# A change to a kernel

A Trainium2 kernel in raw Bass. Each change is traced through the code before it is run; then its result is given, and at the end why.

## The inputs

From the reference program:

~~~python
D_MODEL = 1024
BATCH = 1
SEQ = 512
DEPTH = 2
PLE_DIM = 256
HEAD_DIM = 64
SB_WIDTH = D_MODEL // 4
SB_HEADS = SB_WIDTH // HEAD_DIM
MLA_WIDTH = D_MODEL // 2
MLA_HEADS = MLA_WIDTH // HEAD_DIM
MLA_NOPE_DIM = 64
MLA_ROPE_DIM = 32
MLA_V_DIM = HEAD_DIM
MLA_Q_RANK = 384
MLA_KV_RANK = 256
CONV_WIDTH = D_MODEL // 4
CONV_K = 3
MIX_WIDTH = SB_WIDTH + MLA_WIDTH + CONV_WIDTH
IN_SIZES = (SB_WIDTH, SB_WIDTH, SB_WIDTH,
            MLA_Q_RANK, MLA_KV_RANK, MLA_ROPE_DIM,
            CONV_WIDTH, CONV_WIDTH, CONV_WIDTH)
IN_WIDTH = sum(IN_SIZES)
D_FF = 2816
Q_BLOCK = 128
ROPE_BASE = 10000.0
EPS = 1e-6
NEG_INF = -1e30
N_HEADS_A = 12
N_KV_A = 4
IDX_HEADS = 8
IDX_DIM = 64
IDX_ROPE_DIM = 32
TOPK_MAX = 256
DIL_PATTERNS = ((128, 1), (512, 4), (2048, 16))
HEADS_PER_DIL = 4
N_MEM_HEADS = 4
MEM_TOKENS = 256
D_FF_2 = ((8 * D_MODEL // 3 + 255) // 256) * 256
BLK = 128
ROPE_THETA = 10000.0
NEG = -1e30
A_IN = sum(A_SIZES)
B_IN = sum(B_SIZES)
def setup_inputs(seed=0):
    out = dict(first_inputs(seed))
    for name, value in second_inputs(seed + 1).items():
        if name != "x":
            out[name + "_2"] = value
    return out
def setup_inputs(seed=0):
    import zlib
    import numpy as np
    out = dict(_drawn_inputs(seed))
    spreads = {}
    factors = {'g_mla_q': 6.565,
     'g_mla_kv': 4.512,
     'g_ple_pre': 3.488,
     'l0_norm_mix_2': 7.922,
     'l0_norm_mem_2': 8.0,
     'l0_norm_ffn_2': 7.766,
     'l1_norm_mix_2': 8.0,
     'l1_norm_mem_2': 22.373,
     'l1_norm_ffn_2': 21.551}
    for name, (base, spread) in spreads.items():
        noise = np.random.default_rng([zlib.crc32(name.encode()), seed]).standard_normal(out[name].shape)
        drawn = base * np.exp(spread * noise) if base else spread * noise
        out[name] = __import__('jax').numpy.asarray(drawn.astype(out[name].dtype))
    for name, factor in factors.items():
        out[name] = (out[name] * factor).astype(out[name].dtype)
    return out
~~~

## The kernel

This version passes the check below. Parts that the changes do not touch are left out, as marked.

~~~python
from contextlib import ExitStack, contextmanager
import numpy as np
import concourse.bass as bass
from concourse import mybir
P = 128
D, S, DEPTH = 1024, 512, 2
KD = D // P
QB = S // P
PLE = 256
HD = 64
FF = 2816
KF = FF // P
QR, KVR = 384, 256
KQ, KKV = QR // P, KVR // P
MH, NOPE, ROPE = 8, 64, 32
MQ = NOPE + ROPE
SBH = 4
MEM = 256
# ... lines 19 to 23 left out
NEG = -1e30
TAKEN = -3e38
# ... lines 26 to 36 left out
NV = V_CONV + 6
W_FFN0, W_MIX1, W_FFN1, W_FINAL, W_MEM0, W_MEM1, W_FIRST = range(0, 56, 8)
W_INV = 56
# ... lines 40 to 48 stand in the diff
TWO_PI = 2.0 * np.pi
PI_A = float(np.float32(6.28125))
PI_B = float(int((TWO_PI - PI_A) * 2 ** 20) / 2 ** 20)
PI_C = float(TWO_PI - PI_A - PI_B)
ROUND = 12582912.0
class Counts:
# ... lines 55 to 59 left out
        for i, per in self.loops:
# ... lines 61 to 63 left out
    def full(self, s, k=1):
        self.items[s.name] = self.items.get(s.name, 0) + k
        return self._value(s) + self.credit.get(s.name, 0)
    def room(self, s, k=1):
        self.items[s.name] = self.items.get(s.name, 0) + k
        return self._value(s)
    def now(self, s):
        return self._value(s) + self.credit.get(s.name, 0)
# ... lines 72 to 74 left out
        key = (str(self.e.engine), self.calls)
# ... lines 76 to 81 left out
        per = {s: v - before.get(s, 0) for s, v in self.items.items()}
# ... lines 83 to 85 left out
def program(nc, A, trips):
    ctx = ExitStack()
    at = [-(-nc.sbuf_base // 32) * 32]
# ... lines 89 to 93 left out
    def sb(name, shape, dt=F32, offset=None):
        n = int(np.prod(shape[1:])) * (2 if dt == BF16 else 4)
        o = region(-(-n // 32) * 32) if offset is None else offset
        return nc.alloc_sbuf_tensor_at(name, list(shape), dt, offset=o)
    KB = 1024
    X = sb("X", [P, KD, S])
    HHo, HLo = region(16 * KB), region(16 * KB)
    HH = sb("HH", [P, KD, S], F32R, offset=HHo)
    HL = sb("HL", [P, KD, S], F32R, offset=HLo)
# ... lines 103 to 106 left out
    SQo = region(4 * KB)
    SQ = sb("SQ", [P, 2, S], offset=SQo)
    To = region(4 * KB)
    T = sb("T", [P, 2, S], offset=To)
    MRAW = sb("MRAW", [P, NM], offset=To)
    Yo = region(16 * KB)
    Y = sb("Y", [P, KD, S], offset=Yo)
    GS, US = Y[:, 0:2], Y[:, 2:4]
    cf = sb("cf", [P, NC_F])
    mb = sb("mb", [P, NM], BF16)
    identb = sb("identb", [P, P], BF16)
# ... lines 118 to 125 stand in the diff
    ar = region(88 * KB)
    slot_at += [ar + 72 * KB, ar + 80 * KB]
    raw = [sb(f"raw{j}", [P, TILES * P], offset=o) for j, o in enumerate(slot_at)]
    WL = [sb(f"WL{j}", [P, TILES * P], F32R, offset=o) for j, o in enumerate(slot_at)]
    WH = [sb(f"WH{j}", [P, TILES * P], F32R, offset=o + 4 * KB) for j, o in enumerate(slot_at)]
    HIDH = sb("HIDH", [P, KF, S], F32R, offset=ar)
    HIDL = sb("HIDL", [P, KF, S], F32R, offset=ar + KF * 2 * KB)
    PROJ = sb("PROJ", [P, 20, S], offset=ar)
    QM = sb("QM", [P, MH, S], offset=ar + 40 * KB)
    tabF = sb("tabF", [P, 2, S], offset=ar + 40 * KB)
    tabI = sb("tabI", [P, 2, S], offset=ar + 44 * KB)
# ... lines 137 to 140 left out
    NH = sb("NH", [P, KD, MEM], F32R, offset=ar + 56 * KB)
    NL = sb("NL", [P, KD, MEM], F32R, offset=ar + 64 * KB)
    KVM = sb("KVM", [P, 4, MEM], offset=ar + 72 * KB)
# ... lines 144 to 151 stand in the diff
        OH["mem_" + kind], OL["mem_" + kind] = OH[kind], OL[kind]
    PH = sb("PH", [P, 2, S], F32R, offset=HHo + 12 * KB)
    PL = sb("PL", [P, 2, S], F32R, offset=HLo + 12 * KB)
# ... lines 155 to 160 stand in the diff
    SBL = sb("SBL", [P, 10 * P], offset=Yo + 6 * KB)
    SBW = sb("SBW", [P, 10 * P], offset=Yo + 11 * KB)
    POSI = sb("POSI", [P, S], I32, offset=HLo)
# ... lines 164 to 167 left out
    PA, PB, PC, PD = (ctx.enter_context(nc.psum_tensor(f"ps{x}", [P, 2, S], F32)) for x in "ABCD")
    MS_Y, MS_X = PD[:, 0], PD[:, 1]
    credit = {}
    def sem(name, start=0):
        credit[name] = start
        return ctx.enter_context(nc.semaphore(name))
# ... lines 174 to 194 left out
    pj_done = sem("pj_done", 2)
    vt_ready, vt_done = sem("vt_ready"), sem("vt_done", 2)
    z_ready, zl_ready, zsp_ready, e_ready, w_ready = map(sem, ("z_ready", "zl_ready", "zsp_ready", "e_ready", "w_ready"))
    sbo_ready = sem("sbo_ready")
    cv_ready = sem("cv_ready")
    oh_ready, ol_ready = sem("oh_ready"), sem("ol_ready")
# ... lines 201 to 203 left out
    rot_ready, rot_done = sem("rot_ready"), sem("rot_done", 2)
    s_ready, nm_ready, p_exp, p_norm, pt_ready, pv_done = map(sem, ("s_ready", "nm_ready", "p_exp", "p_norm", "pt_ready", "pv_done"))
    pt_done = sem("pt_done", 2)
    key_shared = sem("key_shared")
# ... lines 208 to 213 stand in the diff
    pos_in, tab_saved = sem("pos_in"), sem("tab_saved")
    tab_arg, tab_ok = sem("tab_arg"), sem("tab_ok")
    out_done = sem("out_done")
    saved = {k: nc.dram_tensor(f"table_{k}", (P, 2, S), F32, kind="Internal").ap() for k in "FI"}
    ident, tri, onen = cf[:, C_ID:C_ID + P], cf[:, C_TRI:C_TRI + P], cf[:, C_ONEN:C_ONEN + P]
# ... lines 219 to 221 left out
    C_CONV, C_SQ, C_SK, C_SV, C_CQ, C_KR = 0, 8, 10, 12, 14, 19
    def mla_rows():
        for c in range(MH // 2):
            for b in range(QB):
                for h in (2 * c, 2 * c + 1):
                    n = (b + 1) * P
                    q = QM[0:MQ, h, b * P:(b + 1) * P]
                    yield h, q, [(PROJ[0:MQ, h, 0:n], mb[:, M_CAUSAL:M_CAUSAL + P], b * P, 0, n)], \
                        [VTM[:, j, h * HD:(h + 1) * HD] for j in range(b + 1)], slice(b * P, (b + 1) * P)
    def dsa_rows():
        for c in range(6):
            for b in range(QB):
                for half in range(2):
                    r = slice(64 * half, 64 * half + 64)
                    kv = 2 * (c // 3) + half
                    n = (b + 1) * P
# ... lines 238 to 255 stand in the diff
                for h in (2 * c, 2 * c + 1):
                    r = slice(64 * (h % 2), 64 * (h % 2) + 64)
                    yield h, PROJ[r, first_q + h // 2, b * P:(b + 1) * P], \
                        [(KVM[r, h // 2, :], None, 0, 0, MEM)], \
                        [values[:, j, h * HD:(h + 1) * HD] for j in range(MB)], slice(b * P, (b + 1) * P)
    CHUNKS = {"dsa": [10, 11, 12, 13, 14, 15] + list(range(10)) + [16, 17], "dil": list(range(IN_DIL))}
    QUERIES = {"dsa": [0, 1, 2, 3, 4, 5, 16, 17], "dil": [0, 1, 6, 7, 12, 13, 18, 19]}
# ... lines 263 to 287 stand in the diff
    def row_width(row):
        return max(seg[-2] + seg[-1] for seg in row[2])
    def groups(blocks):
        return [(g, min(4, blocks - g)) for g in range(0, blocks, 4)]
    def pairs_of(which):
        rows = RAN[which]()
# ... lines 294 to 302 left out
    def v_list(which):
        if which == "sb":
            return [([PROJ[:, C_SV + c, b * P:(b + 1) * P] for b in range(QB)], VT[:, 0, :, c * P:(c + 1) * P]) for c in range(2)]
        if which == "mla":
            return [([PROJ[:, C_SV + c, b * P:(b + 1) * P] for b in range(QB)], VTM[:, :, c * P:(c + 1) * P]) for c in range(4)]
        if which == "dsa":
            return [([PROJ[:, 8 + c, b * P:(b + 1) * P] for b in range(QB)], VT[:, 0, :, c * P:(c + 1) * P]) for c in range(2)]
        if which in ("mem_dsa", "mem_dil"):
            return [([KVM[:, 2 + c, b * P:(b + 1) * P] for b in range(MB)], VMEM[which[4:]][:, :, c * P:(c + 1) * P]) for c in range(2)]
        out = [([PROJ[:, 4 + c, b * P:(b + 1) * P] for b in range(QB)], VT[:, 0, :, c * P:(c + 1) * P]) for c in range(2)]
        for g in (1, 2):
            out += [([PROJ[:, 6 * g + 4 + c, b::QB] for b in range(QB)], VT[:, g, :, c * P:(c + 1) * P]) for c in range(2)]
        return out
# ... lines 316 to 324 left out
    block = ctx.enter_context(nc.Block())
# ... lines 326 to 329 left out
        def load(j, lag):
            v = n.room(piece_used)
            sp.wait_ge(piece_used, v + (AHEAD - lag))
            sp.dma_start(raw[j][:], A["w"][bass.ds(v - 1, 1)].rearrange("a p n -> p (a n)")).then_inc(landed[j], 16)
# ... lines 334 to 379 left out
        def ring(pieces, tiles=TILES):
# ... lines 381 to 384 left out
        def rounds(pieces, tiles=TILES):
# ... lines 386 to 423 left out
    def _(pe):
# ... lines 425 to 431 left out
        def piece(slot, out, hi, lo, tiles, start=True, stop=True, cols=(0, P), first_tile=0, done=piece_used):
# ... lines 433 to 552 left out
        def project_mix():
# ... lines 554 to 558 left out
            with n.loop((IN_A - 6) // 4):
                for p in range(4):
                    pe.wait_ge(pj_done, n.room(pj_done))
                    whole(PA[:, p % 2])
        def project_gates():
            first_pair((PC[:, 0], PC[:, 1]))
            mean_square_x()
            pe.wait_ge(em_done, n.now(em_done))
            for g in range(2, KD):
                if g >= 4:
                    pe.wait_ge(pj_done, n.now(pj_done) + g - 1)
                whole(PA[:, g % 2], RING + g - 2 if g < 4 else None)
            n.room(pj_done, KD)
        def to_tokens(which):
# ... lines 573 to 584 stand in the diff
        def stick_breaking_and_latent_heads():
            def z(u):
                h, b = SB_UNITS[u]
# ... lines 588 to 591 left out
                pe.matmul(sb_bank(b)[:, 0:P], identb[:], mb[:, M_STRICT:M_STRICT + P], start=False, stop=True).then_inc(z_ready, 1)
            def r(u):
                h, b = SB_UNITS[u]
                pe.wait_ge(zsp_ready, n.full(zsp_ready))
                for k in range(b, QB):
                    o = sb_bank(b)[:, (k - b) * P:]
                    mm = pe.matmul(o, tri if k == b else onen, SBL[:, sb_at(k):sb_at(k) + sb_w(k)], start=False,
                                   stop=k == QB - 1, skip_group_check=True)
                mm.then_inc(e_ready, 1)
            def pv(h):
                pe.wait_ge(w_ready, w_base + QB * (h + 1))
                for b in range(QB):
                    o = PD[64 * (h % 2):64 * (h % 2) + 64, h // 2, b * P:S]
                    mm = pe.matmul(o, VT[:, 0, b, h * HD:(h + 1) * HD], SBW[:, sb_at(b):sb_at(b) + sb_w(b)],
# ... lines 606 to 630 left out
        def turn(which):
            pe.wait_ge(vt_done, n.now(vt_done))
            pe.wait_ge(pt_done, n.now(pt_done))
            rotate(rope_list(which))
        def rotate(ropes):
# ... lines 636 to 641 stand in the diff
            pe.wait_ge(rot_done, n.now(rot_done))
            pe.wait_ge(vt_done, n.now(vt_done))
            pe.wait_ge(ol_ready, n.now(ol_ready))
# ... lines 645 to 651 stand in the diff
                    for x, (h, q, segs, values, cols) in enumerate(pairs[j]):
                        qa, key, mask, at_mask, at_key, w = (q, *segs[s]) if q is not None else segs[s]
                        mm = pe.matmul(score_bank(which, 2 * j + x)[:, at_key:at_key + w], qa, key, start=at_key % S == 0,
                                       stop=mask is None, skip_group_check=True)
                for x, (h, q, segs, values, cols) in enumerate(pairs[j]):
                    for seg in segs:
                        mask, at_mask = seg[-4], seg[-3]
                        if mask is not None:
                            mm = pe.matmul(score_bank(which, 2 * j + x)[:, at_mask:at_mask + mask.shape[-1]], identb[:], mask,
                                           start=False, stop=True, skip_group_check=True)
                mm.then_inc(s_ready, 1)
            def turn_pair(j):
                nonlocal turns
                pe.wait_ge(p_norm, n.full(p_norm, 2))
                blocks = [probs(which, 2 * j + x)[:, b * P:(b + 1) * P] for x in range(2) for b in range(len(pairs[j][x][3]))]
                for g, m in groups(len(blocks)):
                    pe.wait_ge(pt_done, n.room(pt_done))
                    for b in range(m):
                        t = pe.transpose(PC[:, turns % 2, b * P:(b + 1) * P], blocks[g + b], ident)
                    t.then_inc(pt_ready, 1)
                    turns += 1
            def weigh(j):
                nonlocal weighed
                if j % 4 == 0 and j >= 8:
                    pe.wait_ge(ol_ready, out_base + j // 4 - 1)
                weighed += len(groups(pair_blocks(pairs[j])))
                pe.wait_ge(pt_done, turned_base + weighed)
                blocks = len(pairs[j][0][3])
                for b in range(blocks):
                    for x, (h, q, segs, values, cols) in enumerate(pairs[j]):
                        o = PD[64 * x:64 * x + 64, (h // 2) % 2, cols]
                        mm = pe.matmul(o, values[b], turned(which, j, x * blocks + b), start=b == 0, stop=b == blocks - 1,
                                       skip_group_check=True)
                mm.then_inc(pv_done, 1)
# ... lines 686 to 695 stand in the diff
            pe.wait_ge(ol_ready, n.now(ol_ready))
            pe.wait_ge(pt_done, n.now(pt_done))
            with n.loop(KD // 4):
# ... lines 699 to 706 left out
        def next_piece(p, between=None):
            pe.wait_ge(pj_done, n.room(pj_done))
# ... lines 709 to 714 left out
        def project_dsa():
            base = n.now(lr_ready)
# ... lines 717 to 792 left out
        for kind in ("dsa", "dil"):
            if kind == "dsa":
# ... lines 795 to 799 left out
                attend("mem_dsa")
                pe.wait_ge(sel_ready, n.full(sel_ready, QB))
                attend("dsa")
# ... lines 803 to 812 stand in the diff
                pe.wait_ge(ol_ready, n.now(ol_ready))
                pe.wait_ge(pt_done, n.now(pt_done))
                for m in range(KD):
# ... lines 816 to 819 left out
                    piece(held, PC[:, m % 2], OH["dil"], OL["dil"], 4, first_tile=4 * (m % 2), done=piece_used if m % 2 else part_done)
# ... lines 821 to 823 left out
    def _(act):
        n = Counts(act, credit, trips)
        def load(dst, src, s):
            act.dma_start(dst, src).then_inc(s, 16)
# ... lines 828 to 840 left out
        def rstd(src, out, size, ready, extra=0.0, w=S):
# ... lines 842 to 869 left out
        def squares(chunks, bank, size, out, extra=0.0, w=S):
# ... lines 871 to 906 left out
        def outputs(pieces, tabs=()):
            if tabs:
                tables_for(ACT.Sin)
            for m in range(KD):
# ... lines 911 to 913 left out
                act.activation(SQ[:, m % 2], PC[:, m % 2], ACT.Square).then_inc(ysq_ready, 1)
                act.activation(Y[:, m], PC[:, m % 2], ACT.Copy).then_inc(out_free, 1)
                if m < 2 * len(tabs):
                    tab = tabs[m // 2][:, m % 2]
                    act.wait_ge(tab_arg, n.full(tab_arg))
                    act.activation(tab, tab, ACT.Sin).then_inc(tab_ok, 1)
                    n.full(tab_ok)
# ... lines 921 to 930 stand in the diff
                e = SBE[:, u % 3, 0:sb_w(b)]
                act.wait_ge(z_ready, n.full(z_ready))
                if u >= 3:
# ... lines 934 to 936 left out
                act.activation(e, e, ACT.Exp, scale=-1.0).then_inc(act_step, 1)
                act.wait_ge(act_step, n.full(act_step))
                act.activation(e, e, ACT.Ln, bias=1.0).then_inc(zl_ready, 1)
            def weight(u):
# ... lines 941 to 944 left out
                act.activation(SBW[:, sb_at(b):sb_at(b) + sb_w(b)], sb_bank(b), ACT.Exp).then_inc(w_ready, 1)
# ... lines 946 to 953 left out
            for c in range(2):
                act.activation(HH[:, c], PD[:, c], ACT.Copy).then_inc(oh_ready, 1)
        def attend(which):
            pairs = pairs_of(which)
# ... lines 958 to 966 stand in the diff
                nonlocal turns
                slots = turned_slots(which)
# ... lines 969 to 979 stand in the diff
                    copy_turned(j - late)
                if j - late > 0 and (j - late) % 4 == 0:
                    c = (j - late - 1) // 4
                    act.wait_ge(pv_done, used_base + j - late)
                    act.activation(OH[which][:, O_AT[which] + c], PD[:, c % 2], ACT.Copy).then_inc(oh_ready, 1)
            n.full(pv_done, len(pairs))
# ... lines 986 to 988 left out
        with n.loop(DEPTH) as layer:
# ... lines 990 to 1012 left out
            for m in range(KD):
                act.wait_ge(pj_done, n.full(pj_done))
# ... lines 1015 to 1021 left out
            residual(lambda k: v_col(V_NEXT + k))
        for kind in ("dsa", "dil"):
            pieces = IN_DSA if kind == "dsa" else IN_DIL
            n.full(piece_used, pieces + 4)
# ... lines 1026 to 1032 stand in the diff
                act.activation(NH[:, k], NRAW[:, k], ACT.Copy, scale=w_col((W_MEM0 if kind == "dsa" else W_MEM1) + k)).then_inc(ch_ready, 1)
            if kind == "dsa":
                act.wait_ge(vt_ready, n.full(vt_ready))
                act.activation(WIT[:], PC[:, 0].rearrange("p (b c) -> p b c", c=P)[:, :, 0:IDXH],
                               ACT.Copy, scale=float(IDXH ** -0.5 * HD ** -0.5)).then_inc(vt_done, 1)
                for i, (b, h) in enumerate(LOGITS):
                    w = (b + 1) * P
# ... lines 1040 to 1049 stand in the diff
            pre_norm((lambda k: w_col(W_MIX1 + k)) if kind == "dsa" else None)
    @block.vector
    def _(dve):
        n = Counts(dve, credit, trips)
        for s in (pj_done, mla_done, rot_done, lr_used):
            dve.sem_inc(s, credit[s.name])
        dve.sem_inc(sq_used, 2)
        dve.sem_inc(pt_done, 2)
        def step(ins):
            ins.then_inc(dve_step, 1)
            dve.wait_ge(dve_step, n.full(dve_step))
# ... lines 1061 to 1189 left out
        def low_of(src, c, which="mla"):
            dve.wait_ge(oh_ready, n.full(oh_ready))
            dve.tensor_tensor(OL[which][:, c], src, OH[which][:, c], ALU.subtract).then_inc(ol_ready, 1)
# ... lines 1193 to 1228 left out
        def share_key():
            dve.wait_ge(rot_done, n.now(rot_done))
            dve.wait_ge(mla_done, n.now(mla_done))
            for h in range(MH):
                ins = dve.tensor_copy(PROJ[NOPE:MQ, h], PROJ[NOPE:MQ, C_KR])
            ins.then_inc(key_shared, 1)
        def attend(which, half_rounds=0):
            pairs = pairs_of(which)
            ahead, late = ahead_of(which)
            done = 0
            def some_of_selection():
                nonlocal done
                if done < half_rounds:
                    half_round(2 * TOPK // 8 - half_rounds + done)
                    done += 1
            def peak(j):
# ... lines 1245 to 1256 stand in the diff
                step(dve.reciprocal(stat[:, at:at + 2, 2:3], stat[:, at:at + 2, 1:2]))
                for x, row in enumerate(pairs[j]):
# ... lines 1259 to 1275 stand in the diff
            dve.scalar_tensor_tensor(out=PROJ[:, m], in0=mix_bank(p) if kind == "dsa" or p < 2 else PA[:, p % 2],
                                     scalar=HD ** -0.5 if m in QUERIES[kind] else 1.0, in1=RS[:],
                                     op0=ALU.mult, op1=ALU.mult).then_inc(pj_done, 1)
            n.full(pj_done)
        def memory_low(kind):
            for k in range(KD):
                dve.wait_ge(ch_ready, n.full(ch_ready))
                dve.scalar_tensor_tensor(out=NL[:, k], in0=NRAW[:, k], scalar=w_col((W_MEM0 if kind == "dsa" else W_MEM1) + k),
                                         in1=NH[:, k], op0=ALU.mult, op1=ALU.subtract).then_inc(cl_ready, 1)
# ... lines 1285 to 1290 left out
        def logit(i):
# ... lines 1292 to 1294 left out
            if h == 0:
                ins = dve.tensor_scalar(score[b][:], T[:, i % 2, 0:w], WIT[:, b, h:h + 1], None, ALU.mult)
# ... lines 1297 to 1337 left out
        for ins in (dve.memset(lnsc[:], float(np.log(MQ ** -0.5))),
                    dve.tensor_copy(mb[:], MRAW[:]), dve.tensor_copy(identb[:], ident)):
# ... lines 1340 to 1380 left out
        for kind in ("dsa", "dil"):
            dve.wait_ge(rs_ready, n.full(rs_ready))
            if kind == "dsa":
# ... lines 1384 to 1408 left out
                selection()
                attend("dsa")
            else:
# ... lines 1412 to 1418 stand in the diff
                    g, c = p // 6, p % 6
                    if g < 3 and c >= 4:
                        turn(ropes[4 * g + 2 * (c - 4):4 * g + 2 * (c - 4) + 2])
# ... lines 1422 to 1429 stand in the diff
        dve.wait_ge(rs_ready, n.full(rs_ready))
        for k in range(KD):
            dve.scalar_tensor_tensor(out=Y[:, k], in0=X[:, k], scalar=w_col(W_FINAL + k), in1=RS[:],
                                     op0=ALU.mult, op1=ALU.mult).then_inc(yb_ready, 1)
def constants():
    cf = np.zeros((P, NC_F), np.float32)
    k = np.arange(P)
    cf[k, C_ID + k] = 1
    cf[:, C_TRI:C_TRI + P] = -(k[:, None] >= k[None, :]).astype(np.float32)
    cf[:, C_ONEN:C_ONEN + P] = -1
    inv = np.zeros((P, 3), np.float32)
    for col, (c, starts, half) in enumerate(((C_PMLA, (NOPE,), ROPE // 2), (C_PFULL, (0, 64), HD // 2), (C_PIDX, (0, 64), 16))):
        f = (np.float32(BASE) ** (-np.arange(half, dtype=np.float32) / np.float32(half))).astype(np.float32)
        for s in starts:
            for i in range(half):
                cf[s + half + i, c + s + i] = -1
# ... lines 1446 to 1460 stand in the diff
    out = np.zeros((PIECES, P, TILES, P), np.float32)
    at = 0
    def put(*parts):
# ... lines 1464 to 1504 left out
    cols = np.concatenate([np.arange(h * HD, (h + 1) * HD) for h in order])
# ... lines 1506 to 1535 left out
def vectors(a, inv):
    cols = lambda g: np.asarray(g).reshape(-1, P).T
    out = []
    for l in range(DEPTH):
        nxt = a["g_ffn1_pre"][l + 1] if l + 1 < DEPTH else a["l0_norm_mix_2"]
        out += [cols(a[k][l]) for k in ("g_ffn1_post", "g_ffn2_post", "g_mix_pre", "g_mix_post", "g_ffn2_pre", "g_ple_pre", "g_ple_post")]
        out += [cols(nxt), cols(a["g_mla_q"][l]), cols(a["g_mla_kv"][l])]
        out += [cols(a["w_conv"][l, k]) for k in range(3)]
    out += [cols(a[k]) for k in ("l0_norm_ffn_2", "l1_norm_mix_2", "l1_norm_ffn_2", "final_norm_2", "l0_norm_mem_2", "l1_norm_mem_2")]
    out += [cols(a["g_ffn1_pre"][0]), inv]
# ... lines 1546 to 1554 stand in the diff
def build(nc, arrays, trips):
    A = {k: nc.dram_tensor(f"in_{k}", v.shape, mybir.dt.from_np(v.dtype), kind="ExternalInput").ap() for k, v in arrays.items()}
    A["out"] = nc.dram_tensor("out_0", (KD, P, S), F32, kind="ExternalOutput").ap()
    program(nc, A, trips)
# ... lines 1559 to 1569 left out
~~~

## The check

Each version is built for the chip and then run in the instruction-level simulator with its race detector on. The run must end, and the outputs must be finite and agree with the reference within bounds. A version can fail by a data race, a semaphore race, a deadlock, NaN or inf, wrong values, a read of memory that it has not written, or a refusal by the build. The simulator fills memory that was never written with NaN and refuses most reads of bytes that still belong to an earlier tile.

## Change 1, to the kernel above

~~~diff
--- before.py
+++ after.py
@@ -40,9 +40,10 @@
 NW = W_INV + 3
 C_ID, C_TRI, C_ONEN, C_PMLA, C_PFULL, C_PIDX = range(0, 6 * P, P)
 NC_F = 6 * P
-M_CAUSAL, M_STRICT, M_DIL16 = 0, P, 2 * P
-NM = 3 * P
-NBAND = QB * S
+M_STRICT, M_BAND, M_CAUSAL, M_DIL16 = 0, P, 2 * P, 3 * P
+NM = 4 * P
+E_TO_BLOCK, E_TO_STEP, E_STEP, E_BLOCK = 0, P, 2 * P, 2 * P + QB
+NE = 2 * P + 2 * QB
 F32, F32R, BF16, I32 = mybir.dt.float32, mybir.dt.float32r, mybir.dt.bfloat16, mybir.dt.int32
 ALU, ACT, AX = mybir.AluOpType, mybir.ActivationFunctionType, mybir.AxisListType
 LOG_EXP = "natural_log_exp_and_others"
@@ -118,8 +119,8 @@
     VALL = sb("VALL", [P, DEPTH * NV + NW])
     VL = sb("VL", [P, NV])
     tabM = sb("tabM", [P, 2, S])
-    zero = sb("zero", [P, 1])
-    epsc, lnsc = sb("epsc", [P, 1]), sb("lnsc", [P, 1])
+    scalars = sb("scalars", [P, 4])
+    zero, epsc, lnsc = (scalars[:, i:i + 1] for i in range(3))
     stat = sb("stat", [P, 8, 4])
     top8 = sb("top8", [P, QB, 8])
     WIT = sb("WIT", [P, QB, IDXH])
@@ -144,8 +145,13 @@
     VT = sb("VT", [P, 3, QB, 4 * HD], offset=ar + 76 * KB)
     VTM = VT[:, 1:3].rearrange("p a b c -> p (a b c)").rearrange("p (b c) -> p b c", b=QB)
     VMEM = {"dsa": sb("VMEMa", [P, MB, 4 * HD], offset=ar + 80 * KB), "dil": sb("VMEMb", [P, MB, 4 * HD], offset=ar + 48 * KB)}
-    band_raw = sb("band_raw", [P, NBAND], offset=ar + 48 * KB)
-    band = sb("band", [P, NBAND], BF16, offset=ar + 44 * KB)
+    exch = sb("exch", [P, NE], offset=ar + 44 * KB)
+    ST = sb("ST", [P, 2, 2, 4 * QB], offset=ar + 44 * KB + 1088)
+    XT = sb("XT", [P, 2, 2, 4 * QB], offset=ar + 44 * KB + 1344)
+    XD = sb("XD", [P, 2, 2, 4 * QB], offset=ar + 44 * KB + 1600)
+    XM = sb("XM", [P, 2, QB, 2 * 4 * QB], offset=ar + 44 * KB + 1856)
+    XN = sb("XN", [P, 2, 4 * QB], offset=ar + 44 * KB + 2880)
+    XF = sb("XF", [P, 2, 4 * QB], offset=ar + 44 * KB + 3008)
     OH = {"dsa": sb("OHa", [P, KD, S], F32R, offset=ar + 56 * KB), "dil": sb("OHb", [P, KD // 2, S], F32R, offset=ar + 56 * KB), "mla": HH}
     OL = {"dsa": sb("OLa", [P, KD, S], F32R, offset=ar + 16 * KB), "dil": sb("OLb", [P, KD // 2, S], F32R, offset=ar + 64 * KB), "mla": HL}
     for kind in ("dsa", "dil"):
@@ -155,6 +161,8 @@
     PRAW = sb("PRAW", [P, 2, S], offset=HLo + 8 * KB)
     NRAW = sb("NRAW", [P, KD, MEM], offset=Yo)
     PR = sb("PR", [P, 8 * S], offset=Yo)
+    PR2 = sb("PR2", [P, 8 * S], offset=HLo)
+    PRM = sb("PRM", [P, 8 * MEM], offset=SQo)
     PRT = {"mla": sb("PRTa", [P, 4 * S], offset=SQo)}
     PRT["dsa"] = PRT["dil"] = PRT["mem_dsa"] = PRT["mem_dil"] = sb("PRTb", [P, 8 * S], offset=HHo)
     SBE = sb("SBE", [P, 3, S], offset=Yo)
@@ -208,6 +216,7 @@
     part_done = sem("part_done")
     lg_ready, lr_ready, lr_used = sem("lg_ready"), sem("lr_ready"), sem("lr_used", 2)
     sel_ready = sem("sel_ready")
+    xm_ready, x_got, x_taken, xd_ready, xe_ready = map(sem, ("xm_ready", "x_got", "x_taken", "xd_ready", "xe_ready"))
     p_in, p_ready = sem("p_in"), sem("p_ready")
     em_done = sem("em_done")
     mem_in, late_in = sem("mem_in"), sem("late_in")
@@ -238,18 +247,22 @@
                     yield 2 * c + half, PROJ[r, c, b * P:(b + 1) * P], \
                         [(PROJ[r, 6 + c // 3, 0:n], SEL[b][:, :], 0, 0, n)], \
                         [VT[:, 0, j, kv * HD:(kv + 1) * HD] for j in range(b + 1)], slice(b * P, (b + 1) * P)
-    def dil_rows():
-        for c in range(2):
-            for b in range(QB):
-                for half in range(2):
-                    h, r = 2 * c + half, slice(64 * half, 64 * half + 64)
-                    q = [PROJ[r, 6 * g + c, b::QB] for g in range(3)]
-                    k = [PROJ[r, 2 + c, :], PROJ[r, 8 + c, b::QB], PROJ[r, 14 + c, b::QB]]
-                    segs = [(q[0], k[0], band[:, b * S:(b + 1) * S], 0, 0, S), (q[1], k[1], mb[:, M_CAUSAL:M_CAUSAL + P], S, S, P),
-                            (q[2], k[2], mb[:, M_DIL16:M_DIL16 + P], S + P, S + P, P)]
-                    hc = slice(h * HD, (h + 1) * HD)
-                    yield h, None, segs, [VT[:, 0, j, hc] for j in range(QB)] + [VT[:, 1, b, hc], VT[:, 2, b, hc]], \
-                        slice(b, S, QB)
+    DIL_PAIRS = [(c, b) for c in range(2) for b in range(QB)]
+    dil_bank = lambda j, x: (PA, PB)[j % 2][:, x]
+    dil_first = lambda b: 0 if b > 0 else P
+    dil_stat = lambda c, b, x: (2 * c + x) * QB + b
+    dil_part = lambda b, g: slice(dil_first(b), 2 * P) if g == 0 else slice(2 * P, S)
+    def dil_probs(j, x):
+        i = 2 * j + x
+        return (PR, PR2)[i // 8][:, i % 8 * S:(i % 8 + 1) * S]
+    def dil_turns(j):
+        b = DIL_PAIRS[j][1]
+        return [(x, k) for x in range(2) for k in range(0 if b > 0 else 1, 4)]
+    def dil_values(c, b, x, k):
+        hc = slice((2 * c + x) * HD, (2 * c + x + 1) * HD)
+        return (VT[:, 0, b - 1 + k, hc], slice(b * P, (b + 1) * P)) if k < 2 else (VT[:, k - 1, b, hc], slice(b, S, QB))
+    dil_turned_at = lambda j, i: (j % 4 * 8 + i) * P
+    dil_turn_bank = lambda t: (PC, PA)[t % 4 // 2][:, t % 2]
     def mem_rows(first_q, values):
         for c in range(2):
             for b in range(QB):
@@ -263,25 +276,21 @@
     PLAIN = 9
     LOGITS = [(b, h) for b in range(1, QB) for h in range(IDXH)]
     EARLY = IN_DSA + 4 - 15
-    RAN = {"mla": lambda: list(mla_rows()), "dsa": lambda: list(dsa_rows()), "dil": lambda: list(dil_rows()),
+    RAN = {"mla": lambda: list(mla_rows()), "dsa": lambda: list(dsa_rows()),
            "mem_dsa": lambda: list(mem_rows(16, VMEM["dsa"])), "mem_dil": lambda: list(mem_rows(18, VMEM["dil"]))}
     O_AT = {"mla": 2, "dsa": 0, "dil": 0, "mem_dsa": 6, "mem_dil": 2}
     def ahead_of(which):
-        return (1, 1) if which == "dil" else (2, 2)
-    def row_at(which):
-        return 2 * S if which == "dil" else S
+        return 2, 3
     def score_bank(which, i):
-        if which == "dil":
-            return (PA, PB)[i % 2][:, :, :].rearrange("p a n -> p (a n)")
         return (PA, PB)[i % 4 // 2][:, i % 2]
     def probs(which, i):
-        w = row_at(which)
-        at = i % (8 * S // w) * w
-        return PR[:, at:at + w]
+        if which == "mem_dil":
+            return PRM[:, i % 8 * MEM:(i % 8 + 1) * MEM]
+        return PR[:, i % 8 * S:(i % 8 + 1) * S]
     def turned_slots(which):
-        return PRT[which].shape[-1] // (2 * row_at(which))
+        return PRT[which].shape[-1] // (2 * S)
     def turned(which, pair, block):
-        at = pair % turned_slots(which) * 2 * row_at(which) + block * P
+        at = pair % turned_slots(which) * 2 * S + block * P
         return PRT[which][:, at:at + P]
     def pair_blocks(pair):
         return len(pair[0][3]) + len(pair[1][3])
@@ -573,12 +582,13 @@
             pe.wait_ge(pj_done, n.now(pj_done))
             pe.wait_ge(rot_done, n.now(rot_done))
             pe.wait_ge(pt_done, n.now(pt_done))
-            for v, (src, dst) in enumerate(v_list(which)):
-                pe.wait_ge(vt_done, n.room(vt_done))
-                bank = PC[:, v % 2]
-                for b, s in enumerate(src):
-                    t = pe.transpose(bank[:, b * P:(b + 1) * P], s, ident)
-                t.then_inc(vt_ready, 1)
+            for v, tokens in enumerate(v_list(which)):
+                to_token(tokens, v)
+        def to_token(tokens, v):
+            pe.wait_ge(vt_done, n.room(vt_done))
+            for b, s in enumerate(tokens[0]):
+                t = pe.transpose(PC[:, v % 2, b * P:(b + 1) * P], s, ident)
+            t.then_inc(vt_ready, 1)
         def latent_norm():
             squares(KQ, out=PB[:, 0])
             squares(KKV, out=PB[:, 1])
@@ -636,6 +646,66 @@
             for v, (src, rows, tab, perm) in enumerate(ropes):
                 pe.wait_ge(rot_done, n.room(rot_done))
                 pe.matmul(PC[0:rows, v % 2], cf[0:rows, perm:perm + rows], src[0:rows], start=True, stop=True).then_inc(rot_ready, 1)
+        def dil_scores():
+            pe.wait_ge(rot_done, n.now(rot_done))
+            pe.wait_ge(pj_done, n.now(pj_done))
+            base = n.now(p_exp)
+            tokens = v_list("mem_dil") + v_list("dil")
+            for j, (c, b) in enumerate(DIL_PAIRS):
+                if j >= 2:
+                    pe.wait_ge(p_exp, base + 2 * (j - 2) + 2)
+                rows = [slice(0, 64), slice(64, 128)]
+                near = slice(b * P - P if b > 0 else 0, (b + 1) * P)
+                for x, r in enumerate(rows):
+                    pe.matmul(dil_bank(j, x)[:, dil_first(b):2 * P], PROJ[r, c, b * P:(b + 1) * P], PROJ[r, 2 + c, near],
+                              start=True, stop=False, skip_group_check=True)
+                for g in (1, 2):
+                    for x, r in enumerate(rows):
+                        pe.matmul(dil_bank(j, x)[:, (1 + g) * P:(2 + g) * P], PROJ[r, 6 * g + c, b::QB], PROJ[r, 6 * g + 2 + c, b::QB],
+                                  start=False, stop=False, skip_group_check=True)
+                for x in range(2):
+                    pe.matmul(dil_bank(j, x)[:, dil_first(b):2 * P], identb[:], mb[:, M_BAND + dil_first(b):M_CAUSAL + P],
+                              start=False, stop=True, skip_group_check=True)
+                    mm = pe.matmul(dil_bank(j, x)[:, 2 * P:S], identb[:], mb[:, M_CAUSAL:M_DIL16 + P],
+                                   start=False, stop=True, skip_group_check=True)
+                mm.then_inc(s_ready, 1)
+                to_token(tokens[j], j)
+            n.full(p_exp, 2 * len(DIL_PAIRS))
+        def dil_exchange():
+            pe.wait_ge(xm_ready, n.full(xm_ready))
+            for layout, at in ((0, E_TO_STEP), (1, E_TO_BLOCK)):
+                mm = pe.matmul(MS_X[:, layout * P:(layout + 1) * P], exch[:, at:at + P], XM[:, layout].rearrange("p r n -> p (r n)"),
+                               start=layout == 0, stop=layout == 1, skip_group_check=True)
+            mm.then_inc(x_got, 1)
+        def dil_weigh():
+            base, out_base = n.now(pt_done), n.now(ol_ready)
+            turns, weighed = 0, 0
+            for j in range(len(DIL_PAIRS) + 2):
+                if j < len(DIL_PAIRS):
+                    blocks = dil_turns(j)
+                    pe.wait_ge(p_norm, n.full(p_norm, 2))
+                    for g, m in groups(len(blocks)):
+                        pe.wait_ge(pt_done, base + max(turns - 3, 0))
+                        for i, (x, k) in enumerate(blocks[g:g + m]):
+                            t = pe.transpose(dil_turn_bank(turns)[:, i * P:(i + 1) * P], dil_probs(j, x)[:, k * P:(k + 1) * P], ident)
+                        t.then_inc(pt_ready, 1)
+                        turns += 1
+                if j >= 2:
+                    c, b = DIL_PAIRS[j - 2]
+                    blocks = dil_turns(j - 2)
+                    if j == 2:
+                        pe.wait_ge(ol_ready, out_base)
+                    weighed += len(groups(len(blocks)))
+                    pe.wait_ge(pt_done, base + weighed)
+                    for i in sorted(range(len(blocks)), key=lambda i: (blocks[i][1], blocks[i][0])):
+                        x, k = blocks[i]
+                        v, cols = dil_values(c, b, x, k)
+                        at = dil_turned_at(j - 2, i)
+                        mm = pe.matmul(PD[64 * x:64 * x + 64, c, cols], v, PRT["dil"][:, at:at + P], start=b == 0 and k == 1,
+                                       stop=b == QB - 1 and k == 3, skip_group_check=True)
+                    mm.then_inc(pv_done, 1)
+            n.room(pt_done, turns)
+            n.full(ol_ready, 2)
         def attend(which):
             pairs = pairs_of(which)
             ahead, late = ahead_of(which)
@@ -645,7 +715,7 @@
             exp_base, out_base, turned_base = n.now(p_exp), n.now(ol_ready), n.now(pt_done)
             turns, weighed = 0, 0
             def scores(j):
-                if j >= ahead:
+                if j >= ahead or which == "mem_dil":
                     pe.wait_ge(p_exp, exp_base + 2 * (j - ahead) + 2)
                 last = len(pairs[j][0][2]) - 1
                 for s in range(last + 1):
@@ -686,10 +756,14 @@
             for j in range(len(pairs) + late + 1):
                 if j < len(pairs):
                     scores(j)
+                if which == "mem_dil" and j == 1:
+                    dil_exchange()
+                if which == "mem_dil" and j == 6:
+                    pe.wait_ge(x_taken, n.full(x_taken))
+                if 0 <= j - late < len(pairs):
+                    turn_pair(j - late)
                 if j - late - 1 >= 0:
                     weigh(j - late - 1)
-                if 0 <= j - late < len(pairs):
-                    turn_pair(j - late)
             n.full(p_exp, 2 * len(pairs))
             n.full(ol_ready, len(pairs) // 4)
         def out_projection(which, normed=True):
@@ -803,10 +877,9 @@
             else:
                 project_dil()
                 memory_heads()
-                to_tokens("mem_dil")
-                to_tokens("dil")
-                attend("dil")
+                dil_scores()
                 attend("mem_dil")
+                dil_weigh()
             if kind == "dsa":
                 out_projection("dsa", False)
             else:
@@ -921,10 +994,44 @@
                     if m == 2 * len(tabs) - 1:
                         tables_for(LOG_EXP)
         def to_tokens(which):
-            for v, (src, dst) in enumerate(v_list(which)):
-                act.wait_ge(vt_ready, n.full(vt_ready))
-                bank = PC[:, v % 2, 0:len(src) * P].rearrange("p (b c) -> p b c", c=P)
-                act.activation(dst, bank, ACT.Copy).then_inc(vt_done, 1)
+            for v, tokens in enumerate(v_list(which)):
+                to_token(tokens, v)
+        def to_token(tokens, v):
+            src, dst = tokens
+            act.wait_ge(vt_ready, n.full(vt_ready))
+            bank = PC[:, v % 2, 0:len(src) * P].rearrange("p (b c) -> p b c", c=P)
+            act.activation(dst, bank, ACT.Copy).then_inc(vt_done, 1)
+        def dil_exponentials():
+            tokens = v_list("mem_dil") + v_list("dil")
+            for j, (c, b) in enumerate(DIL_PAIRS):
+                act.wait_ge(nm_ready, n.full(nm_ready))
+                for x in range(2):
+                    at = dil_stat(c, b, x)
+                    for g in range(2):
+                        part = dil_part(b, g)
+                        ins = act.activation(dil_probs(j, x)[:, part], dil_bank(j, x)[:, part], ACT.Exp, bias=ST[:, g, 0, at:at + 1],
+                                             accum_out=ST[:, g, 1, at:at + 1])
+                    ins.then_inc(p_exp, 1)
+                to_token(tokens[j], j)
+        def dil_exchange():
+            act.wait_ge(xd_ready, n.full(xd_ready))
+            act.activation(XD[:], XD[:], ACT.Exp).then_inc(xe_ready, 1)
+        def dil_weigh():
+            used_base, turns = n.now(pv_done), 0
+            for j in range(len(DIL_PAIRS) + 2):
+                if j < len(DIL_PAIRS):
+                    if j >= 4:
+                        act.wait_ge(pv_done, used_base + j - 3)
+                    for g, m in groups(len(dil_turns(j))):
+                        at = dil_turned_at(j, g)
+                        act.wait_ge(pt_ready, n.full(pt_ready))
+                        act.activation(PRT["dil"][:, at:at + m * P], dil_turn_bank(turns)[:, 0:m * P], ACT.Copy).then_inc(pt_done, 1)
+                        turns += 1
+                if j >= 2 and (j - 1) % 4 == 0:
+                    c = (j - 2) // 4
+                    act.wait_ge(pv_done, used_base + j - 1)
+                    act.activation(OH["dil"][:, c], PD[:, c], ACT.Copy).then_inc(oh_ready, 1)
+            n.full(pv_done, len(DIL_PAIRS))
         def stick_breaking():
             def log1p(u):
                 h, b = SB_UNITS[u]
@@ -958,9 +1065,10 @@
             ahead, late = ahead_of(which)
             used_base, turns = n.now(pv_done), 0
             def exponentials(j):
-                act.wait_ge(nm_ready, n.full(nm_ready))
                 for x, row in enumerate(pairs[j]):
                     i, w = 2 * j + x, row_width(row)
+                    if x == 0:
+                        act.wait_ge(nm_ready, n.full(nm_ready, 2))
                     act.activation(probs(which, i)[:, 0:w], score_bank(which, i)[:, 0:w], ACT.Exp, bias=stat[:, i % 8, 0:1],
                                    accum_out=stat[:, i % 8, 1:2]).then_inc(p_exp, 1)
             def copy_turned(j):
@@ -969,11 +1077,13 @@
                 if j >= slots:
                     act.wait_ge(pv_done, used_base + j - slots + 1)
                 for g, m in groups(pair_blocks(pairs[j])):
-                    at = j % slots * 2 * row_at(which) + g * P
+                    at = j % slots * 2 * S + g * P
                     act.wait_ge(pt_ready, n.full(pt_ready))
                     act.activation(PRT[which][:, at:at + m * P], PC[:, turns % 2, 0:m * P], ACT.Copy).then_inc(pt_done, 1)
                     turns += 1
             for j in range(len(pairs) + late + 1):
+                if which == "mem_dil" and j == 3:
+                    dil_exchange()
                 if j < len(pairs):
                     exponentials(j)
                 if 0 <= j - late < len(pairs):
@@ -1026,7 +1136,7 @@
             n.full(pj_done, pieces + 4)
             load(NRAW[:], A["mem"], mem_in)
             load(tabF[:], saved["F"], late_in)
-            load(*((tabI[:], saved["I"]) if kind == "dsa" else (band_raw[:], A["band"])), late_in)
+            load(*((tabI[:], saved["I"]) if kind == "dsa" else (exch[:], A["exch"])), late_in)
             act.wait_ge(mem_in, n.full(mem_in, 16))
             squares([NRAW[:, k] for k in range(KD)], MS_Y, D, YSS, w=MEM)
             for k in range(KD):
@@ -1040,10 +1150,15 @@
                     act.wait_ge(lg_ready, n.full(lg_ready))
                     act.wait_ge(lr_used, n.room(lr_used))
                     act.activation(T[:, i % 2, 0:w], PB[:, i % 2, 0:w], ACT.Relu).then_inc(lr_ready, 1)
-            to_tokens("mem_" + kind)
-            to_tokens(kind)
-            for which in ("mem_dsa", "dsa") if kind == "dsa" else ("dil", "mem_dil"):
-                attend(which)
+            if kind == "dsa":
+                to_tokens("mem_dsa")
+                to_tokens("dsa")
+                attend("mem_dsa")
+                attend("dsa")
+            else:
+                dil_exponentials()
+                attend("mem_dil")
+                dil_weigh()
             n.full(piece_used, KD if kind == "dsa" else KD // 2)
             pre_norm(lambda k: w_col((W_FFN0 if kind == "dsa" else W_FFN1) + k))
             ffn(False)
@@ -1245,12 +1360,8 @@
                 at = 2 * j % 8
                 w = row_width(pairs[j][0])
                 dve.wait_ge(s_ready, n.full(s_ready))
-                if which == "dil":
-                    dve.tensor_reduce(stat[:, at, 0:1], score_bank(which, 0)[:, 0:w], AX.X, ALU.max, negate=True)
-                    ins = dve.tensor_reduce(stat[:, at + 1, 0:1], score_bank(which, 1)[:, 0:w], AX.X, ALU.max, negate=True)
-                else:
-                    ins = dve.tensor_reduce(stat[:, at:at + 2, 0:1], (PA, PB)[j % 2][:, :, 0:w], AX.X, ALU.max, negate=True)
-                ins.then_inc(nm_ready, 1)
+                dve.tensor_reduce(stat[:, at:at + 2, 0:1], (PA, PB)[j % 2][:, :, 0:w], AX.X, ALU.max,
+                                  negate=True).then_inc(nm_ready, 2)
             def normalize(j):
                 at = 2 * j % 8
                 dve.wait_ge(p_exp, n.full(p_exp, 2))
@@ -1259,17 +1370,67 @@
                     p = probs(which, 2 * j + x)[:, 0:row_width(row)]
                     dve.tensor_scalar(p, p, stat[:, at + x, 2:3], None, ALU.mult).then_inc(p_norm, 1)
             for j in range(len(pairs) + late + 1):
+                if which == "mem_dil" and j in (1, 2, 4):
+                    (dil_spread, dil_gather, dil_factors)[(1, 2, 4).index(j)]()
                 some_of_selection()
-                if ahead == 1 and 0 < j <= len(pairs):
-                    normalize(j - 1)
                 if j < len(pairs):
                     peak(j)
                 some_of_selection()
-                if ahead == 2 and 0 < j <= len(pairs):
+                if 0 < j <= len(pairs):
                     normalize(j - 1)
                 if j - late > 0 and (j - late) % 4 == 0:
                     c = (j - late - 1) // 4
                     low_of(PD[:, c % 2], O_AT[which] + c, which)
+        def dil_peaks():
+            for j, (c, b) in enumerate(DIL_PAIRS):
+                both = ST[:, :, 0].rearrange("p g (h b) -> p h g b", b=QB)[:, 2 * c:2 * c + 2, :, b:b + 1]
+                banks = (PA, PB)[j % 2][:, :, :].rearrange("p x (g n) -> p x g n", g=2)
+                dve.wait_ge(s_ready, n.full(s_ready))
+                if b > 0:
+                    dve.tensor_reduce(both, banks, AX.X, ALU.max, negate=True).then_inc(nm_ready, 1)
+                else:
+                    dve.tensor_reduce(both[:, :, 0], banks[:, :, 0, P:2 * P], AX.X, ALU.max, negate=True)
+                    dve.tensor_reduce(both[:, :, 1], banks[:, :, 1], AX.X, ALU.max, negate=True).then_inc(nm_ready, 1)
+        def dil_spread():
+            dve.wait_ge(p_exp, n.full(p_exp, 2 * len(DIL_PAIRS)))
+            for layout, col in ((0, E_STEP), (1, E_BLOCK)):
+                for i in range(QB):
+                    ins = dve.tensor_scalar(XM[:, layout, i], ST[:, layout].rearrange("p k n -> p (k n)"), exch[:, col + i:col + i + 1],
+                                            None, ALU.mult)
+            ins.then_inc(xm_ready, 1)
+        def dil_gather():
+            dve.wait_ge(x_got, n.full(x_got))
+            for layout, src, col in ((1, MS_X[:, 0:P], E_BLOCK), (0, MS_X[:, P:2 * P], E_STEP)):
+                got = src.rearrange("p (a k h n) -> p a k h n", a=QB, k=2, h=4)
+                out = XT[:, layout].rearrange("p k (h a) -> p a k h", a=QB)
+                for i in range(QB):
+                    one = exch[:, col + i:col + i + 1]
+                    if i == 0:
+                        ins = dve.tensor_scalar(out, got[:, :, :, :, i], one, None, ALU.mult)
+                    else:
+                        ins = dve.scalar_tensor_tensor(out=out, in0=got[:, :, :, :, i], scalar=one, in1=out, op0=ALU.mult, op1=ALU.add)
+                    step(ins)
+            dve.sem_inc(x_taken, 1)
+            step(dve.tensor_tensor(XN[:], ST[:, :, 0], XT[:, :, 0], ALU.min))
+            dve.tensor_tensor(XD[:, 0], XN[:], ST[:, :, 0], ALU.subtract)
+            dve.tensor_tensor(XD[:, 1], XN[:], XT[:, :, 0], ALU.subtract).then_inc(xd_ready, 1)
+        def dil_factors():
+            dve.wait_ge(xe_ready, n.full(xe_ready))
+            step(dve.tensor_tensor(XN[:], XD[:, 0], ST[:, :, 1], ALU.mult))
+            step(dve.tensor_tensor(XF[:], XD[:, 1], XT[:, :, 1], ALU.mult))
+            step(dve.tensor_tensor(XN[:], XN[:], XF[:], ALU.add))
+            step(dve.reciprocal(XN[:], XN[:]))
+            step(dve.tensor_tensor(XF[:], XD[:, 0], XN[:], ALU.mult))
+        def dil_normalize():
+            for j, (c, b) in enumerate(DIL_PAIRS):
+                for x in range(2):
+                    at = dil_stat(c, b, x)
+                    for g in range(2):
+                        p = dil_probs(j, x)[:, dil_part(b, g)]
+                        ins = dve.tensor_scalar(p, p, XF[:, g, at:at + 1], None, ALU.mult)
+                    ins.then_inc(p_norm, 1)
+            for c in range(2):
+                low_of(PD[:, c], c, "dil")
         def take(kind, p):
             m = CHUNKS[kind][p]
             dve.wait_ge(piece_used, n.full(piece_used))
@@ -1412,7 +1573,6 @@
                 for p in range(4):
                     take(kind, p)
                 dve.wait_ge(late_in, n.full(late_in, 32))
-                dve.tensor_copy(band[:], band_raw[:])
                 ropes = rope_list("dil")
                 for p in range(4, IN_DIL):
                     take(kind, p)
@@ -1422,8 +1582,9 @@
                 memory_low(kind)
                 for c in range(4):
                     take_memory(c)
-                attend("dil")
+                dil_peaks()
                 attend("mem_dil")
+                dil_normalize()
             plain_residual((1, 1) if kind == "dsa" else (0, 1), lambda k: w_col((W_FFN0 if kind == "dsa" else W_FFN1) + k))
             ffn(False)
             plain_residual((3, 3), (lambda k: w_col(W_MIX1 + k)) if kind == "dsa" else None)
@@ -1446,15 +1607,17 @@
                 cf[s + i, c + s + half + i] = 1
                 inv[s + i, col] = inv[s + half + i, col] = f[i]
     m = np.zeros((P, NM), np.float32)
-    band = np.zeros((P, NBAND), np.float32)
+    exch = np.zeros((P, NE), np.float32)
     q, key = k[:, None], k[None, :]
     m[:, M_CAUSAL:M_CAUSAL + P] = np.where(key <= q, 0, NEG)
+    m[:, M_BAND:M_BAND + P] = np.where(key >= q, 0, NEG)
     m[:, M_STRICT:M_STRICT + P] = np.where(key > q, 0, NEG)
     m[:, M_DIL16:M_DIL16 + P] = np.where((key <= q) & ((q - key) % 4 == 0), 0, NEG)
-    for b in range(QB):
-        d = QB * q + b - np.arange(S)[None, :]
-        band[:, b * S:(b + 1) * S] = np.where((d >= 0) & (d <= 128), 0, NEG)
-    return cf, inv, m, band
+    exch[:, E_TO_BLOCK:E_TO_BLOCK + P] = q % 32 == key // 4
+    exch[:, E_TO_STEP:E_TO_STEP + P] = q // 4 == key % 32
+    exch[:, E_STEP:E_STEP + QB] = q % QB == np.arange(QB)[None, :]
+    exch[:, E_BLOCK:E_BLOCK + QB] = q // 32 == np.arange(QB)[None, :]
+    return cf, inv, m, exch
 def tiles(w, m, width=P):
     return w[:, m * P:m * P + width].reshape(-1, P, width).transpose(1, 0, 2)
 def weight_stream(a):
@@ -1546,9 +1709,9 @@
     return np.ascontiguousarray(np.concatenate(out, 1))
 def lay_out(a):
     chunks = lambda x: np.ascontiguousarray(x.T.reshape(-1, P, x.shape[0]).transpose(1, 0, 2))
-    cf, inv, masks, band = constants()
+    cf, inv, masks, exch = constants()
     p = a["p"][:, 0]
-    return {"x": chunks(a["x"][0]), "w": weight_stream(a), "vec": vectors(a, inv), "cf": cf, "mask": masks, "band": band,
+    return {"x": chunks(a["x"][0]), "w": weight_stream(a), "vec": vectors(a, inv), "cf": cf, "mask": masks, "exch": exch,
             "pos": np.ascontiguousarray(np.broadcast_to(a["positions"], (P, S))),
             "pos2": np.ascontiguousarray(np.broadcast_to(a["positions_2"], (P, S))),
             "mem": chunks(a["mem_2"][0]), "p": np.stack([chunks(p[l]) for l in range(DEPTH)])}
~~~

### Trace

1. Hunks in order.
 - Masks become M_STRICT 0, M_BAND P, M_CAUSAL 2P, M_DIL16 3P; NM is 4P, and NE = 264 is new.
 - `zero, epsc, lnsc` become columns of `scalars`.
 - `band` gives way to `exch`, ST, XT, XD, XM, XN, XF at ar+44K.
 - PR2 is placed on HL, PRM on SQ and T. Five semaphores are added.
 - `dil_rows` is replaced by pair helpers. `ahead_of` returns (2, 3) everywhere.
 - PE gains `to_token`, `dil_scores`, `dil_exchange`, `dil_weigh`; `attend` turns before it weighs.
 - ACT gains the matching functions, and `nm_ready` counts 2 per pair in `attend`.
 - DVE gains peaks, spread, gather, factors and normalize.
 - The host builds the band mask and the exchange matrices.

2. Bytes at ar+44K. `exch` takes 264*4 = 1056, below 1088. ST is 2*2*16*4 = 256, ending at 1344; XT ends at 1600, XD at 1856, XM (2*4*32*4 = 1024) at 2880, XN at 3008, XF at 3136. tabF ends at 44K and VMEMb starts at 48K. tabI shares the place but is loaded only for dsa. MRAW is now 2048 bytes inside T's 4096. Persistent growth is 256 bytes for mb against 64 saved by `scalars`; the total cannot be formed.

3. Does late = 3 overrun PR's four pair slots? Exponentials of pair 4 reuse slot 0. PE turns pair 0 in iteration 3, before `scores(4)` in iteration 4, and ACT reaches exp 4 only through s_ready and nm_ready. Last pair 15 of mla reuses pair 11's slot, turned in iteration 14. `stat` has the same period and pair 0 is normalized in iteration 1. No overrun.

4. Can turning before weighing deadlock mla, with its two PRT slots? ACT's copy of pair 5 waits for `pv_done` used_base+4, the weigh of pair 3. PE does that weigh in iteration 7 and turns pair 5 in iteration 8. The wait is already served. PD: `weigh(8)` in iteration 12 needs one ol_ready, given by DVE in iteration 7. The loop's last trip has j-late = len(pairs), a multiple of 4, so every OH chunk is copied.

5. nm_ready. DVE does `.then_inc(nm_ready, 2)` and ACT waits `n.full(nm_ready, 2)` once per pair; dil uses 1 and 1. Values agree. The Trainium skill's key constraints say compute semaphores increment by 1; whether the builder refuses a 2 on an engine instruction is not printed. `dve.sem_inc(sq_used, 2)` is a separate instruction and does not settle it. It stays open as a small risk.

6. dil_scores, j=0 (c=0, b=0). Near scores go to PA columns 128:256 with start=True, which clears the whole bank's bits; g=1, 2 then overwrite 256:384 and 384:512 with start=False. Masks add M_CAUSAL to 128:256 and causal plus dil16 to 256:512. For j=1, b=1, near keys are 0:256 and the mask is M_BAND then M_CAUSAL. Previous-block distance is 128+q-key, at most 128 exactly when key >= q, the old band. The two heads use row tiles 0 and 64 in different banks, so the row-tile collision named by the skill's PSUM page does not arise. From j=2, PE waits base+2(j-2)+2, so the pair in the same bank has been exponentiated.

7. The removed `to_tokens` waits. dil_scores waits rot_done and pj_done. The dropped pt_done wait is covered, since `out_projection("dsa")` waits it earlier. There are 2+2+4 = 8 tokens for 8 pairs; PE's to_token(j) waits for the copy of j-2, which ACT makes after exp j-2. No circle. VT and VMEM are complete before use: `attend("mem_dil")` begins with a vt_done wait.

8. Is anything live under the new buffers? PR2 covers HL, last read by project_dil on PE before s_ready. PR covers NRAW, whose readers include memory_low on DVE, ahead of dil_peaks. PRM covers SQ and T, 8*256*4 = 8192 bytes in two adjacent regions; the dsa logits' use of T precedes the peaks on DVE. mem_dil uses PRM, so PR and PR2 survive until dil_weigh. PRTb on HH is written first in mem_dil, after the projection.

9. Reuse of PA/PB by mem_dil. `or which == "mem_dil"` makes j=0 wait exp_base-2 (pair 6, PA) and j=1 wait exp_base (pair 7, PB). Both needed waits are present.

10. Exchange algebra. Block place (p, b) is 128b+p; step place (p', b') is 4p'+b'. Hence b' = p%4 and p' = 32b+p//4. Layout 0 is masked with E_STEP (p%4 == i) and gathered where p//4 == p'%32; DVE then picks n = p'//32 with E_BLOCK into XT[:, 1]. Layout 1 masks p'//32 == i, gathers p'%32 == p//4, and picks n = p%4 into XT[:, 0]. Both directions match. A row is 4*2*4*4 = 128 columns, as `got` splits it. All 16 peak and sum entries of both layouts are written over eight pairs.

11. Exchange ordering. DVE at j=1 waits 16 more p_exp, then raises xm_ready; PE exchanges after scores(1); DVE gathers at j=2; ACT exponentiates XD at its j=3; DVE takes it at j=4. PE needs no later DVE step first. MS_X is PD[:, 1]; mem pairs 4 to 7 use that bank from weigh(4), iteration 8, and x_taken is waited at 6. Weighs 0 to 3 use PD[:, 0]. The second matmul's columns have clear bits, so it overwrites. Each DVE dependent result passes through `step`; the two XD writes are independent and xd_ready sits on the later one.

12. Factors. XN = min of negated maxima, so XN-ST is own max minus joint max, never positive. The denominator has at least one term near 1. XF = exp(own)/denominator, applied to either half. No zero divide, no infinity.

13. dil_weigh turns. Bank t%4 over PC and PA; turn t waits base+t-3, the copy of t-4. At t=0 all older copies are in. PA's mem scores were consumed before the last p_norm. PRT slots: ACT at j>=4 waits pv_done j-3, the weigh of pair j-4, done by PE at iteration j-2. For j<4, mem_dil's ACT loop already waited all 8 weighs. Groups for b=0 are 4 and 2, otherwise 4 and 4, the same in both engines.

14. PV accumulation. Only b=0, k=1 has start, once per head, on separate quadrants. Then k=2, 3 write columns b::4, adding at set columns and overwriting at clear ones; b=1's columns 128:256 meet mixed bits and each adds or overwrites correctly. V is block b-1 or b for k 0, 1, and VT[:, 1] or VT[:, 2] for k 2, 3. All K=128, so no differing row tiles. ACT copies PD[:, 0] at j=5 after 4 weighs, while PE is on bank 1; c=1 goes at j=9 after 8. PE waits ol_ready before its first PD write.

15. Weighing. No fault follows from the printed lines. The riskiest new access is the exchange through PD[:, 1] beside mem_dil, closed by `pe.wait_ge(x_taken, n.full(x_taken))` at j == 6. What remains is the increment of 2, the unseen SBUF total and hidden uses of the mask names. The forecast is a pass.

Verdict before the run: it passes the check (chance of passing: 81 in 100).

### Result

The version passed the check. It also gave the right result on a Trainium2 chip.

## Why change 1 passed

A near version failed with a data race:

~~~text
PsumBankConflict: PSUM bank conflict (core 0): PE WRITE(psD) and the earlier PE WRITE(psD) both use PSUM bank 7, partitions 0-31, and nothing orders them: the earlier instruction is PE instruction #12522 and engine PE is only synchronized with PE instructions through #12518. PSUM collision: two Tensor Engine matmuls from different row tiles (stationary operands at SBUF partitions 0 and 32, tiling mode 32x128) write the same PSUM bank quadrant (partitions 0-127 and 0-127) without ordering. The PE array runs different row tiles of one tiling mode concurrently; on trn2 this is NRT error 1004 (PSUM_COLLISION) at 4 or more fp32 columns per matmul and silently wrong sums at 1-2 columns.
[cut]
~~~

From that version to this one:

~~~diff
--- before.py
+++ after.py
@@ -150,7 +150,7 @@
     XT = sb("XT", [P, 2, 2, 4 * QB], offset=ar + 44 * KB + 1344)
     XD = sb("XD", [P, 2, 2, 4 * QB], offset=ar + 44 * KB + 1600)
-    XM = sb("XM", [P, QB, 2 * 4 * QB], offset=ar + 44 * KB + 1856)
-    XN = sb("XN", [P, 2, 4 * QB], offset=ar + 44 * KB + 2368)
-    XF = sb("XF", [P, 2, 4 * QB], offset=ar + 44 * KB + 2496)
+    XM = sb("XM", [P, 2, QB, 2 * 4 * QB], offset=ar + 44 * KB + 1856)
+    XN = sb("XN", [P, 2, 4 * QB], offset=ar + 44 * KB + 2880)
+    XF = sb("XF", [P, 2, 4 * QB], offset=ar + 44 * KB + 3008)
     OH = {"dsa": sb("OHa", [P, KD, S], F32R, offset=ar + 56 * KB), "dil": sb("OHb", [P, KD // 2, S], F32R, offset=ar + 56 * KB), "mla": HH}
     OL = {"dsa": sb("OLa", [P, KD, S], F32R, offset=ar + 16 * KB), "dil": sb("OLb", [P, KD // 2, S], F32R, offset=ar + 64 * KB), "mla": HL}
@@ -674,10 +674,7 @@
         def dil_exchange():
             pe.wait_ge(xm_ready, n.full(xm_ready))
-            pe.matmul(MS_X[:, 0:P], exch[:, E_TO_STEP:E_TO_STEP + P], XM[:].rearrange("p r n -> p (r n)"), start=True, stop=False,
-                      skip_group_check=True)
-            for b in range(QB):
-                r = slice(32 * b, 32 * b + 32)
-                mm = pe.matmul(MS_X[:, P + 32 * b:P + 32 * b + 32], exch[r, E_TO_BLOCK:E_TO_BLOCK + P],
-                               ST[r, 1].rearrange("p k n -> p (k n)"), start=False, stop=b == QB - 1, skip_group_check=True)
+            for layout, at in ((0, E_TO_STEP), (1, E_TO_BLOCK)):
+                mm = pe.matmul(MS_X[:, layout * P:(layout + 1) * P], exch[:, at:at + P], XM[:, layout].rearrange("p r n -> p (r n)"),
+                               start=layout == 0, stop=layout == 1, skip_group_check=True)
             mm.then_inc(x_got, 1)
         def dil_weigh():
@@ -1397,6 +1394,8 @@
         def dil_spread():
             dve.wait_ge(p_exp, n.full(p_exp, 2 * len(DIL_PAIRS)))
-            for r in range(QB):
-                ins = dve.tensor_scalar(XM[:, r], ST[:, 0].rearrange("p k n -> p (k n)"), exch[:, E_STEP + r:E_STEP + r + 1], None, ALU.mult)
+            for layout, col in ((0, E_STEP), (1, E_BLOCK)):
+                for i in range(QB):
+                    ins = dve.tensor_scalar(XM[:, layout, i], ST[:, layout].rearrange("p k n -> p (k n)"), exch[:, col + i:col + i + 1],
+                                            None, ALU.mult)
             ins.then_inc(xm_ready, 1)
         def dil_gather():
~~~

The place most easily broken is the exchange into `MS_X`, which is `PD[:, 1]`. The near version sent the step layout across with four matmuls. Their operands were `exch[r, ...]` and `ST[r, 1]`, where `r = slice(32 * b, 32 * b + 32)`. That makes row tiles at partitions 0, 32, 64 and 96, all writing the same bank on all 128 output partitions with nothing between them.

The message reports psD, bank 7, stationary operands at partitions 0 and 32, mode 32x128. The likely pair is the b = 0 and b = 1 matmuls. Disjoint columns do not help. Both the message and the Trainium skill's PSUM page state the rule: different row tiles may not write one bank × quadrant at the same time. The page also quotes AWS that the ISA cannot restrict this, so software must order such writes.

The passing version selects the 32-partition block by value. `dil_spread` multiplies `ST[:, layout]` by the `E_BLOCK` column, leaving zeros elsewhere, and XM gains a layout dimension to hold it. `mm = pe.matmul(MS_X[:, layout * P:(layout + 1) * P], exch[:, at:at + P], XM[:, layout]...` then contracts over all 128 partitions, so both exchange matmuls use the full array. Each masked sum equals the old sliced one. This version passed on the simulator and on a chip. The near version on a chip: not run; at 32 columns per matmul the message predicts NRT error 1004.

The trace in hindsight. The forecast was right. Steps 10 and 11 decided the exchange: they proved its algebra, its semaphores and its clear bits. They never asked which row tiles its matmuls use, which is where the near version broke. Steps 6 and 14 applied that test to the scores and the weighing only. Step 15 closed the riskiest access with the `x_taken` wait, which does not guard against this fault.

Step 8 rested partly on left-out projection code. The result settles the open doubts: the `nm_ready` increment of 2 was accepted, the SBUF total fitted, and no unseen use of the mask names broke the outputs.

To carry over. When small matmuls into one PSUM bank are added or reshaped, check the start partition and contraction height of each stationary operand: slices at different 32-partition rows in one tiling mode that write the same bank × quadrant need separate banks or quadrants, or ordering, while zero-masked full-height operands avoid row tiles.
